# A change to a kernel

A Trainium2 kernel in raw Bass. Each change is traced through the code before it is run; then its result is given, and at the end why.

## The inputs

From the reference program:

~~~python
D_MODEL = 1024
BATCH = 1
SEQ = 256
DEPTH = 2
HEAD_DIM = 64
RET_HEADS = 4
RET_DK = 64
RET_DV = 128
DIL_HEADS = 4
SB_HEADS = 4
MIX_WIDTH = RET_HEADS * RET_DV + DIL_HEADS * HEAD_DIM + SB_HEADS * HEAD_DIM
IN_SIZES = (RET_HEADS * RET_DK, RET_HEADS * RET_DK, RET_HEADS * RET_DV, RET_HEADS * RET_DV,
            DIL_HEADS * HEAD_DIM, DIL_HEADS * HEAD_DIM, DIL_HEADS * HEAD_DIM,
            SB_HEADS * HEAD_DIM, SB_HEADS * HEAD_DIM, SB_HEADS * HEAD_DIM)
IN_WIDTH = sum(IN_SIZES)
D_FF = 2816
BLOCK = 128
RET_CHUNK = 128
WINDOWS = (128, 512, 2048)
DILATIONS = (1, 4, 16)
ROPE_THETA = 10000.0
ALPHA = (2.0 * DEPTH) ** 0.25
BETA = (8.0 * DEPTH) ** -0.25
LN_EPS = 1e-5
GN_EPS = 1e-6
FFN_RES = 0.5
N_MOD = 9
GRID_W = 64
CTX_LEN = 256
N_Q_HEADS = 8
N_KV_HEADS = 2
ATTN_WIDTH = N_Q_HEADS * HEAD_DIM
KV_WIDTH = N_KV_HEADS * HEAD_DIM
Q_BLOCK = 128
POOL_WINDOWS = (2, 4, 8, 16)
N_POOL_GROUPS = 4
POOL_GROUP_DIM = 128
CONV_WIDTH = D_MODEL
CONV_K = 3
def setup_inputs(seed=0):
    out = dict(first_inputs(seed))
    for name, value in second_inputs(seed + 1).items():
        if name != "x":
            out[name + "_2"] = value
    return out
def setup_inputs(seed=0):
    import zlib
    import numpy as np
    out = dict(_drawn_inputs(seed))
    spreads = {}
    factors = {'b_ada': 5.326,
     'ctx_2': 8.0,
     'c_ctx_2': 5.193,
     'b_mod_2': 8.0,
     'q_norm_g_2': 8.0,
     'k_norm_g_2': 8.0,
     'pool_scale_2': 8.0}
    for name, (base, spread) in spreads.items():
        noise = np.random.default_rng([zlib.crc32(name.encode()), seed]).standard_normal(out[name].shape)
        drawn = base * np.exp(spread * noise) if base else spread * noise
        out[name] = __import__('jax').numpy.asarray(drawn.astype(out[name].dtype))
    for name, factor in factors.items():
        out[name] = (out[name] * factor).astype(out[name].dtype)
    return out
~~~

## The kernel

This version passes the check below. Parts that the changes do not touch are left out, as marked.

~~~python
from contextlib import ExitStack
import numpy as np
import concourse.bass as bass
from concourse import mybir
F32 = mybir.dt.float32
R32 = mybir.dt.float32r
ALU = mybir.AluOpType
ACT = mybir.ActivationFunctionType
AX_X = mybir.AxisListType.X
P = 128
S = 256
TT = S // P
D = 1024
KC = D // P
# ... lines 15 to 17 left out
PAIRS = (TILES - 2) // 4
LAYERS = 2
HD = 64
RDV = 128
NH = 4
# ... lines 23 to 25 left out
EXPERTS = 16
CAP = 2 * S // EXPERTS
NEG = -1.0e30
ALPHA = (2.0 * LAYERS) ** 0.25
LN_EPS, GN_EPS, NORM_EPS = 1e-5, 1e-6, 1e-6
# ... lines 31 to 37 left out
JOBS_LAYER = 3 * PAIRS
assert FIRST_JOBS + LAYERS * JOBS_LAYER == JOBS
MIX_IN_USES = IN_W * D // (P * 2048)
MIX_USES = MIX_IN_USES + D * D // (P * 2048)
MIX_S = tuple(6 + u % 6 for u in range(MIX_IN_USES)) + (0, 1, 2, 6)
MIX_GROUPS = (3, 4, 5, 0, 1, 2)
# ... lines 44 to 49 stand in the diff
    def __init__(self, sem, names):
        self.s, self.names, self.next = sem, list(names), 0
    def at(self, name, inst=0):
        return inst * len(self.names) + self.names.index(name) + 1
    def sig(self, name):
        assert self.names[self.next] == name, (self.names[self.next], name)
        self.next = (self.next + 1) % len(self.names)
        return self.s
def stack_constants():
# ... lines 59 to 93 left out
    out["slot_no"] = np.tile((np.arange(P) % CAP + 1).astype(np.float32), (P, 1))
# ... lines 95 to 98 left out
            pool[g, lo:hi, q] += 1.0 / (hi - lo)
            pool[g, q, q] -= 1.0
# ... lines 101 to 106 stand in the diff
        def sb(name, shape):
            return ctx.enter_context(nc.sbuf_tensor(name, shape, F32))
        def sem(name):
            return ctx.enter_context(nc.semaphore(name))
        def steps(name, names):
            return Steps(sem(name), names)
        ds = bass.ds
# ... lines 114 to 119 left out
        W = sb("W", [P, SLOTS, 2048])
        tmp = sb("tmp", [P, TT, D])
        scr = sb("scr", [P, SCR])
        W_mod = sb("W_mod", [P, 2, 2048])
        x_tok = sb("x_tok", [P, TT, D])
# ... lines 125 to 133 stand in the diff
        first_row = [mod_out, mod_acc[:, 0:256]]
        cond = sb("cond", [P, JOBS, KC])
        cond_now = sb("cond_now", [P, KC, 32])
# ... lines 137 to 142 left out
        u_scale = sb("u_scale", [P, KC])
        u_shift = sb("u_shift", [P, KC])
# ... lines 145 to 147 left out
        stats = sb("stats", [P, 8, 6])
        mv = sb("mv", [P, 8, 2])
        rstd = sb("rstd", [P, 8])
# ... lines 151 to 157 stand in the diff
            n = int(np.prod(shape))
            v = of[:, at:at + n]
            names = "abcd"[:len(shape)]
            if len(shape) > 1:
                v = v.rearrange(f"p ({' '.join(names)}) -> p {' '.join(names)}", **dict(zip(names[:-1], shape)))
            return v
# ... lines 164 to 192 left out
        wm0, wm1 = W_mod[:, 0, :], W_mod[:, 1, :]
# ... lines 194 to 199 left out
        routeT = part(wm1, 800, 2, 32)
        slot_no = wm1[:, 880:1008]
# ... lines 202 to 210 left out
        xeT = carve(0, KC, EXPERTS * CAP)
        xe_now = carve(4096, KC, CAP)
# ... lines 213 to 218 stand in the diff
        sel = carve(6656, TT, EXPERTS * CAP)
        s_const = sem("constants_loaded")
        s_cvec = sem("conditions_loaded")
        pe_cols = sem("first_columns_in_psum")
# ... lines 223 to 228 stand in the diff
        bias_landed = sem("mod_bias_landed")
        odd_bias = sem("odd_mixer_bias_landed")
        zeroed = sem("zeroed")
# ... lines 232 to 245 left out
        pe_down = sem("pe_down")
        cols_landed = sem("shift_scale_landed")
        cols_ready = sem("scale_plus_one")
        rows_landed = sem("gate_landed")
# ... lines 250 to 257 left out
        tr_first = sem("uT_first_tile")
        pn_x = sem("x_tok_tiles")
# ... lines 260 to 272 left out
        m2_pe = steps("mix2_pe", "c0 c1 p00 p01 p10 p11 p02 p12 kT q pool0 pool1 S0 S1 grp0 grp1 T0 S2".split()
# ... lines 274 to 280 left out
        cv_pe = steps("conv_pe", [f"f{fb}" for fb in range(KC)] + ["out"])
        cv_act = steps("conv_act", [f"f{fb}" for fb in range(KC)])
# ... lines 283 to 292 stand in the diff
        LAYER_FILLS = [STEPS + 1] * 3 + [STEPS] * 3 + [3] + [2] * 5
        fills = [LAYERS * n for n in LAYER_FILLS]
        before = {}
        for phase, slots_, units in (("in", MIXIN_S, 1), ("out", MIXOUT_S, 1), ("moe0", range(SLOTS), 2 * EXPERTS),
                                     ("cin", range(SLOTS), 1), ("cout", range(4), 1),
# ... lines 298 to 307 stand in the diff
            def mod_bias_row(job, first=False):
                if not first:
                    sp.wait_ge(mod_taken, job)
# ... lines 311 to 365 left out
            for l in range(LAYERS):
# ... lines 367 to 370 left out
                for u in range(MIX_USES):
# ... lines 372 to 378 left out
                    elif s >= 6:
                        last = u - 6 if u < MIX_IN_USES else s
# ... lines 381 to 385 left out
                    else:
                        r0 = 256 * (u - MIX_IN_USES)
# ... lines 388 to 392 left out
            for g in (2, 0, 1, 3, 4):
# ... lines 394 to 397 left out
                sp.dma_start(part(W[:, s, :], 0, KC, 256),
                             A["w_mix_in"][:, 256 * g:256 * g + 256].rearrange("(k p) n -> p k n", p=P)
                             ).then_inc(landed[s], 16)
            def rows_of(w, s, g):
                sp.dma_start(part(W[:, s, :], 0, 2, D), w[256 * g:256 * g + 256, :].rearrange("(k p) n -> p k n", p=P)
                             ).then_inc(landed[s], 16)
            for g in range(4):
# ... lines 405 to 445 stand in the diff
            sp.wait_ge(s_out, 16 * TT)
        @block.gpsimd
        def _(pool):
            pool.memset(mod_bias[:, :], 0.0).then_inc(zeroed, 1)
            pool.dma_start(cvec[:, 0, :, :], A["cvec"]).then_inc(s_cvec, 16)
            def columns(s, row, need=None):
# ... lines 452 to 459 left out
                if s:
                    for n, dst in (("ln_g", gain_c), ("ln_b", bias_c)):
                        pool.dma_start(dst[:, :], A[n][s - 1:s, :].rearrange("a (k p) -> p (a k)", p=P)).then_inc(cols_landed, 16)
            def gate(s, row, need=None):
                if need is not None:
                    pool.wait_ge(mod_stored, need)
                pool.wait_ge(pn_x, s * 2 + 2)
# ... lines 467 to 472 stand in the diff
                    pool.wait_ge(x_biased, s - 1)
                pool.dma_start(gain_row[:, :], A["ln_g"][ds(s - 1, 1), :].to_broadcast([P, D])).then_inc(gain_landed, 16)
            def bias(s):
                pool.wait_ge(x_gained, s)
                pool.dma_start(gain_row[:, :], A["ln_b"][ds(s - 1, 1), :].to_broadcast([P, D])).then_inc(lnb_landed, 16)
# ... lines 478 to 511 left out
            for s in range(6, 10):
# ... lines 513 to 516 left out
                if s < 9:
# ... lines 518 to 523 stand in the diff
            ident = K["ident"]
            def mod_quarter(job, done, c, bank=6, first=None):
                if c == 0:
                    if first is None:
                        pe.wait_ge(mod_taken, job)
                    pe.wait_ge(cond_set, done + 1)
# ... lines 530 to 556 left out
            def turn_tile(ready, t):
                pe.wait_ge(pn_x, ready)
                for kc in range(KC):
                    c = P * (kc % 4)
                    ins = pe.transpose(psum[:, 4 + 2 * t + kc // 4, c:c + P], x_tok[:, t, P * kc:P * kc + P], ident[:, :])
                    if kc % 4 == 3:
                        ins.then_inc(tr_pe, 1)
# ... lines 564 to 572 stand in the diff
                f0 = 1 + l * (2 * TILES) + k * TILES
                def gate_up(t, i=0):
                    pe.wait_ge(lo_gu, f0 + i * 4 + (t + 1))
                    if t >= 2:
                        pe.wait_ge(dve_h, f0 + i * 4 + (t - 1))
                    for g in range(2):
                        for n, (w, u) in enumerate(((gu_hi, u_hi), (gu_lo, u_hi), (gu_hi, u_lo))):
                            if t == 0 and g == 0 and n == 2:
                                pe.wait_ge(u_low, l * 2 + (k + 1))
                            for kc in range(KC):
                                ins = pe.matmul(psum[:, 4 + t % 2, S * g:S * g + S], w[:, t % 2, g, kc, :],
                                                u[:, kc, :], start=(n == 0 and kc == 0),
                                                stop=(n == 2 and kc == KC - 1))
                    ins.then_inc(pe_gu, 1)
                def down(t, i=0):
                    pe.wait_ge(lo_d, f0 + i * 4 + (t + 1))
                    pe.wait_ge(dve_h, f0 + i * 4 + (t + 1))
                    for tt in range(TT):
                        for n, (h_, w) in enumerate(((h_hi, d_hi), (h_hi, d_lo), (h_lo, d_hi))):
                            for h in range(2):
                                ins = pe.matmul(psum[:, 2 * tt + h, :], h_[:, t % 2, P * tt:P * tt + P],
                                                w[:, t % 2, 512 * h:512 * h + 512], start=(t == 0 and n == 0),
                                                stop=(t == TILES - 1 and n == 2), skip_group_check=True)
                        if t == TILES - 1 and tt == 0:
                            ins.then_inc(acc_t0, 1)
                    ins.then_inc(pe_down, 1)
# ... lines 599 to 624 left out
            def mixer(l):
                def slot(u):
# ... lines 627 to 646 left out
                def scores(b):
                    kind, hb = ATT[b]
                    for hh in range(2):
                        q, k_ = qm[:, NH * kind + 2 * hb + hh, :], kT[:, 2 * kind + hb, :]
# ... lines 651 to 852 left out
            for b in range(2):
# ... lines 854 to 857 left out
                ins.then_inc(m2_pe.sig(f"yT{b}"), 1)
            pe.wait_ge(m2_act.s, m2_act.at("yT0"))
            pe.wait_ge(m2_dve.s, m2_dve.at("yT1"))
# ... lines 861 to 868 stand in the diff
                for t in range(TT):
                    ins = pe.transpose(psum[0:EXPERTS, 5, P * t:P * t + P], routeT[:, t, EXPERTS:2 * EXPERTS], ident[:, :])
                ins.then_inc(r_pe.sig("affT"), 1)
                pe.wait_ge(r_dve.s, r_dve.at("slot", layer))
                for t in range(TT):
                    ins = pe.transpose(psum[:, 5, EXPERTS * t:EXPERTS * t + EXPERTS], route[0:EXPERTS, 3, P * t:P * t + P],
                                       ident[0:EXPERTS, 0:EXPERTS])
                ins.then_inc(r_pe.sig("slotT"), 1)
# ... lines 877 to 924 stand in the diff
                        pe.wait_ge(r_act.s, r_act.at("s6", layer))
                        pe.wait_ge(r_dve.s, r_dve.at("s7", layer))
                    for tt in range(TT):
# ... lines 928 to 939 stand in the diff
            for fb in range(KC):
                if fb >= 2:
                    pe.wait_ge(cv_dve.s, cv_dve.at(f"f{fb - 2}"))
                for n in range(3):
# ... lines 944 to 947 left out
                    for kc in range(KC):
                        ins = pe.matmul(o, part(W[:, s, :], 0, KC, 256)[:, kc, P * (fb % 2):P * (fb % 2) + P], uT[:, kc, :],
                                        start=(kc == 0), stop=(kc == KC - 1))
# ... lines 951 to 958 stand in the diff
            copy = ACT.Identity
# ... lines 960 to 969 left out
            def turn_tiles(inst, s, split=False):
                act.wait_ge(tr_pe, inst * 4 + 3)
                for kc in range(KC // 2):
                    src = psum[:, 6, P * kc:P * kc + P]
                    ins = act.activation(uT[:, kc, P:S], src, copy, bias=u_shift[:, kc:kc + 1], scale=u_scale[:, kc:kc + 1])
                if split:
                    act.drain()
                    ins = act.activation(u_hi[:, 0:4, :], uT[:, 0:4, :], copy)
                ins.then_inc(tr_act, 1)
            def turn_first(inst, s):
                act.wait_ge(cols_ready, s + 1)
                for kc in range(KC):
                    if kc % 4 == 0:
# ... lines 983 to 989 stand in the diff
            def norm_turn(s, inst, split=False):
# ... lines 991 to 1009 left out
            def ffn(l, k, then=None):
# ... lines 1011 to 1018 left out
                def silu(t, i=0):
                    act.wait_ge(pe_gu, f0 + i * 4 + (t + 1))
                    if t >= 1:
                        act.wait_ge(dve_h, f0 + i * 4 + (t - 1))
                    act.activation(silu_g[:, t % 2, :], psum[:, 4 + t % 2, 0:S], ACT.Silu).then_inc(act_silu, 1)
# ... lines 1024 to 1129 left out
            for b in range(4):
# ... lines 1131 to 1133 left out
                for q in range(2):
                    kc = 2 * b + q
                    ins = act.activation(ctx_uT[:, kc, :], psum[:, 4 + b, S * q:S * q + S], copy, bias=ctx_mod[:, 0, kc:kc + 1],
                                         scale=ctx_mod[:, 1, kc:kc + 1])
# ... lines 1138 to 1169 left out
            for n in range(16):
# ... lines 1171 to 1178 left out
                act.wait_ge(m2_pe.s, m2_pe.at(f"T{n}"))
                act.activation(probT[:, n % 2, :], psum[:, 6 + n % 2, :], copy).then_inc(m2_act.sig(f"PT{n}"), 1)
            act.wait_ge(m2_pe.s, m2_pe.at("yT0"))
            act.activation(uT[:, 0:2, :], part(psum[:, 4, :], 0, 2, S), copy).then_inc(m2_act.sig("yT0"), 1)
# ... lines 1183 to 1213 stand in the diff
            for fb in range(KC):
                act.wait_ge(cv_pe.s, cv_pe.at(f"f{fb}"))
# ... lines 1216 to 1225 left out
        def _(dve):
            mul, add, sub = ALU.mult, ALU.add, ALU.subtract
# ... lines 1228 to 1272 left out
            def turn_tiles(inst, split=False):
                dve.wait_ge(tr_pe, inst * 4 + 4)
                for kc in range(KC // 2, KC):
# ... lines 1276 to 1282 stand in the diff
                if split:
                    dve.drain()
                    for h in (1, 0):
                        if h == 0:
                            dve.wait_ge(tr_act, inst + 2)
                        ks = slice(4 * h, 4 * h + 4)
                        ins = dve.tensor_tensor(u_lo[:, ks, :], uT[:, ks, :], u_hi[:, ks, :].bitcast(F32), sub)
                    ins.then_inc(u_low, 1)
            def times_gain(s):
                dve.wait_ge(gain_landed, s * 16)
                for t in range(TT):
                    ins = dve.tensor_tensor(x_tok[:, t, :], x_tok[:, t, :], gain_row[:, :], mul)
                ins.then_inc(x_gained, 1)
# ... lines 1296 to 1300 left out
            def norm(s, summed, alpha, res, eps, last=False):
# ... lines 1302 to 1348 left out
            def ffn(l, k, then=None):
# ... lines 1350 to 1371 left out
                with dve.Fori(0, PAIRS) as i:
                    for t in range(1, 5):
# ... lines 1374 to 1377 left out
                        done = l * JOBS_LAYER + i + 2 * PAIRS * k
# ... lines 1379 to 1441 left out
                        dve.scalar_tensor_tensor(a[:, 0:P], a[:, 0:P], 1.0, K["windows"][:, P:S], mul, mul, accum_out=d[:, 0:1])
                        ins = dve.scalar_tensor_tensor(a[:, P:3 * P], a[:, P:3 * P], 1.0, K["windows"][:, :], mul, mul,
                                                       accum_out=d[:, 1:2])
# ... lines 1445 to 1462 left out
                    dve.tensor_tensor(x[:, :, 0:P], x[:, :, 0:P], both(K["strict"][:, :], P), mul)
                    return dve.tensor_tensor(x[:, :, S:3 * P], x[:, :, S:3 * P], both(K["strict"][:, :], P), mul)
# ... lines 1465 to 1485 left out
                    dve.tensor_tensor(att[b % 2][:, :, 0:S], pair(b)[:, :, 0:S], K["decay"][:, h:h + 2, :], mul)
                    dve.tensor_tensor(att[b % 2][:, :, S:3 * P], pair(b)[:, :, S:3 * P], K["decay"][:, h:h + 2, 0:P], mul
                                      ).then_inc(m_dve.sig(f"r{b}"), 1)
# ... lines 1489 to 1642 left out
            dve.wait_ge(m2_pe.s, m2_pe.at("yT1"))
            dve.tensor_copy(uT[:, 2:4, :], part(psum[:, 5, :], 0, 2, S)).then_inc(m2_dve.sig("yT1"), 1)
            plus_bias(6)
            columns(7, (tr_act, 11))
            norm(6, ((acc_t0, 7), (m2_pe.s, m2_pe.at("out"))), ALPHA, None, NORM_EPS)
# ... lines 1648 to 1654 stand in the diff
                dve.reciprocal(den[:, 0:TT], den[:, 0:TT])
                dve.drain()
                gates = routeT[:, :, EXPERTS:2 * EXPERTS]
                dve.tensor_tensor(gates, gates, den[:, 0:TT].unsqueeze(2).to_broadcast([P, TT, EXPERTS]), mul
                                  ).then_inc(r_dve.sig("aff"), 1)
# ... lines 1660 to 1673 left out
                dve.tensor_tensor(route[X, 3, :], route[X, 3, :], route[X, 1, :], mul).then_inc(r_dve.sig("slot"), 1)
# ... lines 1675 to 1721 stand in the diff
            dve.drain()
# ... lines 1723 to 1734 left out
            columns(9, (tr_act, 13))
# ... lines 1736 to 1742 stand in the diff
    def cols(v):
# ... lines 1744 to 1775 left out
~~~

## The check

Each version is built for the chip and then run in the instruction-level simulator with its race detector on. The run must end, and the outputs must be finite and agree with the reference within bounds. A version can fail by a data race, a semaphore race, a deadlock, NaN or inf, wrong values, a read of memory that it has not written, or a refusal by the build. The simulator fills memory that was never written with NaN and refuses most reads of bytes that still belong to an earlier tile.

## Change 1, to the kernel above

~~~diff
--- before.py
+++ after.py
@@ -44,6 +44,8 @@
 MIX_BANK = (3, 3, 3, 1, 6)
 MIX_CHUNKS = {2: (0, 2), 6: (2, 8), 8: (8, 12), 10: (12, 16), 12: (16, 18)}
 SLOTS = 12
+SPARE = 6
+FEW = 2 * CAP
 UT_TURNS = [0, 1, 3, 4, 5, 7, 9, 10, 11, 12]
 ATT = [(DIL, 0), (STB, 0), (DIL, 1), (STB, 1), (RET, 0), (RET, 1)]
 class Steps:
@@ -101,6 +103,7 @@
     out["pool"] = pool.reshape(4, TT, P, S).transpose(2, 0, 1, 3).astype(np.float32)
     return out
 CONSTS = ("ident", "ones", "later", "strict", "decay", "windows", "closed", "rope1")
+MIXER_ONLY = ("later", "strict", "decay", "windows", "closed", "rope1")
 CONSTS2 = ("pool", "w_grp", "rope2", "qk_gain", "p_scale", "w_router", "conv_w", "slot_no")
 def build(nc, A, out):
     with ExitStack() as ctx:
@@ -125,9 +128,9 @@
         uT = sb("uT", [P, KC, S])
         y_tok = tmp
         first_mod = [W_mod[:, 0, :], W_mod[:, 1, :]] + [W[:, s, :] for s in (6, 7, 3, 4, 5)] + [W_mod[:, 0, :]]
-        gate_row = sb("gate_row", [P, D])
+        gate_att = sb("gate_att", [P, 2, D])
+        gate_row, att_0 = gate_att[:, 0, :], gate_att[:, 1, :]
         gain_row = sb("gain_row", [P, D])
-        att_0 = sb("att_0", [P, D])
         mod_acc = sb("mod_acc", [P, D])
         mod_bias = sb("mod_bias", [P, 256])
         mod_out = sb("mod_out", [P, 256])
@@ -151,7 +154,16 @@
         neg_max = sb("neg_max", [P, 2, 4])
         den = sb("den", [P, 16])
         key_max = sb("key_max", [P, 16])
-        K = {n: sb("k_" + n, list(A[n].shape)) for n in CONSTS}
+        K = {n: sb("k_" + n, list(A[n].shape)) for n in CONSTS if n not in MIXER_ONLY}
+        k_mixer = sb("k_mixer", [P, 2048])
+        at = 0
+        for n in MIXER_ONLY:
+            size = int(np.prod(A[n].shape[1:]))
+            K[n] = k_mixer[:, at:at + size]
+            at += size
+        assert at == 2048
+        K["decay"] = K["decay"].rearrange("p (h s) -> p h s", h=NH)
+        K["rope1"] = K["rope1"].rearrange("p (n t k) -> p n t k", n=4, t=TT)
         qm = sb("qm", [P, 12, S])
         psum = ctx.enter_context(nc.psum_tensor("psum", [P, 8, 512], F32))
         def part(of, at, *shape):
@@ -213,6 +225,9 @@
         e_silu = carve(4352, S)
         e_h = carve(4608, S)
         e_hT = carve(4864, 2, P)
+        spare = [k_mixer[:, :], wm0, part(qm[:, :, :].rearrange("p a b -> p (a b)"), 0, 2048),
+                 gate_att[:, :, :].rearrange("p a d -> p (a d)"), tmp[:, :, :].rearrange("p a b -> p (a b)"),
+                 uT[:, :, :].rearrange("p a b -> p (a b)")]
         R = carve(5120, D)
         G_now = carve(6144, TT, P)
         GT = carve(6400, S)
@@ -223,6 +238,7 @@
         s_const2 = sem("constants2_loaded")
         s_x = sem("x_loaded")
         landed = [sem(f"landed{s}") for s in range(SLOTS)]
+        spare_landed = [sem(f"spare_landed{s}") for s in range(SPARE)]
         first_landed = [sem(f"first_mod_landed{c}") for c in range(8)]
         mod_landed = [sem(f"mod_landed{s}") for s in range(2)]
         mod_freed = [sem(f"mod_freed{s}") for s in range(2)]
@@ -283,10 +299,13 @@
         cv_dve = steps("conv_dve", [f"f{fb}" for fb in range(KC)])
         r_pe = steps("router_pe", ["logits", "affT", "slotT"] + [f"g{k}" for k in range(KC)] + [f"s{k}" for k in range(KC)])
         r_act = steps("router_act", ["exp"] + [f"{a}{k}" for a in "gs" for k in (0, 2, 4, 6)])
-        r_dve = steps("router_dve", ["max", "aff", "slot", "sel"] + [f"{a}{k}" for a in "gs" for k in (1, 3, 5, 7)])
-        e_pe = steps("expert_pe", [f"k{k}" for k in range(KC)] + ["gT", "hT"] + [f"d{q}" for q in range(4)] + ["out"])
+        r_dve = steps("router_dve", ["max", "aff", "slot", "sel"] + [f"g{k}" for k in (1, 3, 5, 7)] + ["rest"]
+                      + [f"s{k}" for k in (1, 3, 5, 7)])
+        e_pe = steps("expert_pe", [f"k{k}" for k in range(KC)] + ["gT", "hT"] + [f"d{q}" for q in range(4)])
+        e_out = sem("expert_output_added")
+        e_set = sem("expert_tokens_and_gates_set")
         e_act = steps("expert_act", ["silu", "hT", "R"])
-        e_dve = steps("expert_dve", ["xG", "h", "gT", "R"])
+        e_dve = steps("expert_dve", ["h", "gT", "R"])
         FFN_TILES = 2 * LAYERS * TILES
         MIXIN_S, MIXOUT_S = (7, 0, 6, 1, 2), (3, 4, 5, 8)
         STEPS = 2 * PAIRS + 1
@@ -298,10 +317,13 @@
                                      ("moe1", range(SLOTS), 2 * EXPERTS)):
             for s in slots_:
                 before[phase, s] = fills[s]
-                fills[s] += units
-        def slot_landed(phase, s, e=0):
-            units = 2 * e + 2 if phase.startswith("moe") else 1
-            return 16 * before[phase, s] + 16 * units
+                fills[s] += units - (2 if phase.startswith("moe") and KC - SPARE <= s < KC else 0)
+        def ring_slot(b):
+            return (b - SPARE) % KC
+        def slot_landed(phase, s):
+            return 16 * before[phase, s] + 16 * (2 if phase.startswith("moe") else 1)
+        def expert_landed(layer, s, e, first):
+            return e * 32 + (slot_landed(f"moe{layer}", s) - (32 if KC - SPARE <= s < KC and not first else 0))
         block = ctx.enter_context(nc.Block())
         @block.sync
         def _(sp):
@@ -405,41 +427,74 @@
                 if g == 3:
                     sp.wait_ge(pe_down, 1 + FFN_TILES)
                 rows_of(A["w_mix_out"], MIXOUT_S[g], g)
-            def expert_slot(layer, e, s):
-                if s < KC:
-                    for n, w in enumerate((A["w_exp_gate"], A["w_exp_up"])):
-                        sp.dma_start(W[:, s, D * n:D * n + D], w[layer, ds(e, 1), P * s:P * s + P, :]
-                                     .rearrange("a p n -> p (a n)")).then_inc(landed[s], 16)
+            def gate_up_block(layer, e, b, to, done):
+                for n, w in enumerate((A["w_exp_gate"], A["w_exp_up"])):
+                    sp.dma_start(to[:, D * n:D * n + D], w[layer, ds(e, 1), P * b:P * b + P, :]
+                                 .rearrange("a p n -> p (a n)")).then_inc(done, 16)
+            def down_block(layer, e, q):
+                sp.dma_start(part(W[:, KC + q, :], 0, 2, D), A["w_exp_down"][layer, ds(e, 1), 256 * q:256 * q + 256, :]
+                             .rearrange("a (k p) n -> p (a k) n", p=P)).then_inc(landed[KC + q], 32)
+            def first_slots(layer, waits):
+                for s, (sem_, n) in waits:
+                    sp.wait_ge(sem_, n)
+                    if s < KC:
+                        gate_up_block(layer, 0, s, W[:, s, :], landed[s])
+                    else:
+                        down_block(layer, 0, s - KC)
+            def spare_slots(layer, waits):
+                for b, (sem_, n) in waits:
+                    sp.wait_ge(sem_, n)
+                    gate_up_block(layer, 1, b, spare[b], spare_landed[b])
+            def ring_block(layer, e, b, used, E):
+                sp.wait_ge(e_pe.s, e_pe.at(f"k{used}", E))
+                s = ring_slot(b)
+                gate_up_block(layer, e, b, W[:, s, :], landed[s])
+            def ring_down(layer, e, q, E):
+                sp.wait_ge(e_pe.s, e_pe.at(f"d{q}", E))
+                down_block(layer, e, q)
+            def expert_stream(layer):
+                E0 = EXPERTS * layer
+                for b in range(SPARE, KC):
+                    ring_block(layer, 1, b, b - SPARE, E0)
+                for b in range(SPARE):
+                    ring_block(layer, 2, b, b + KC - SPARE, E0)
+                for q in range(4):
+                    ring_down(layer, 1, q, E0)
+                for b in range(SPARE, KC):
+                    ring_block(layer, 2, b, b, E0 + 1)
+                for q in range(4):
+                    ring_down(layer, 2, q, E0 + 1)
+                with sp.Fori(3, EXPERTS) as e:
+                    for b in range(KC):
+                        ring_block(layer, e, b, b, e + (E0 - 1))
+                    for q in range(4):
+                        ring_down(layer, e, q, e + (E0 - 1))
+            def m2_done(name):
+                return m2_pe.s, m2_pe.at(name)
+            def late_spares(layer):
+                spare_slots(layer, [(b, (pn_x, 2 * (6 + 2 * layer) + 4)) for b in (3, 4)] + [(5, (r_pe.s, r_pe.at("logits", layer)))])
+            first_slots(0, [(s, (pe_down, 1 + FFN_TILES)) for s in (9, 10, 11)])
+            first_slots(0, [(s, m2_done("p12")) for s in MIXIN_S])
+            spare_slots(0, [(0, m2_done("p12")), (1, m2_done("pool1")), (2, m2_done("S15"))])
+            first_slots(0, [(s, m2_done("out")) for s in MIXOUT_S])
+            late_spares(0)
+            expert_stream(0)
+            for u in range(12):
+                if u < KC:
+                    sp.wait_ge(e_pe.s, e_pe.at(f"k{(u + SPARE) % KC}", EXPERTS - 1))
                 else:
-                    r0 = 256 * (s - KC)
-                    sp.dma_start(part(W[:, s, :], 0, 2, D), A["w_exp_down"][layer, ds(e, 1), r0:r0 + 256, :]
-                                 .rearrange("a (k p) n -> p (a k) n", p=P)).then_inc(landed[s], 32)
-            def slot_use(s):
-                return f"k{s}" if s < KC else f"d{s - KC}"
-            def expert_stream(layer, first_wait):
-                for s in first_wait:
-                    sem_, n = first_wait[s]
-                    sp.wait_ge(sem_, n)
-                    expert_slot(layer, 0, s)
-                with sp.Fori(1, EXPERTS) as e:
-                    for s in range(SLOTS):
-                        sp.wait_ge(e_pe.s, e_pe.at(slot_use(s), e + (EXPERTS * layer - 1)))
-                        expert_slot(layer, e, s)
-            free = {s: (pe_down, 1 + FFN_TILES) for s in (9, 10, 11)}
-            free |= {s: (m2_pe.s, m2_pe.at("p12")) for s in MIXIN_S}
-            free |= {s: (m2_pe.s, m2_pe.at("out")) for s in MIXOUT_S}
-            expert_stream(0, dict(sorted(free.items(), key=lambda f: f[1][1] if f[1][0] is m2_pe.s else -1)))
-            for u in range(12):
-                sp.wait_ge(e_pe.s, e_pe.at(slot_use(u), EXPERTS - 1))
+                    sp.wait_ge(e_pe.s, e_pe.at(f"d{u - KC}", EXPERTS - 1))
                 c0 = D * (u % 3) + 256 * (u // 3)
                 sp.dma_start(part(W[:, u, :], 0, KC, 256), A["w_conv_in"][:, c0:c0 + 256]
                              .rearrange("(k p) n -> p k n", p=P)).then_inc(landed[u], 16)
             for s in range(4):
                 sp.wait_ge(cv_pe.s, cv_pe.at(f"f{2 * (s // 3) + 1}"))
                 rows_of(A["w_conv_out"], s, s)
-            free = {s: (cv_pe.s, cv_pe.at(f"f{2 * (s // 3) + 1}")) for s in range(4, SLOTS)}
-            free |= {s: (cv_pe.s, cv_pe.at("out")) for s in range(4)}
-            expert_stream(1, free)
+            first_slots(1, [(s, (cv_pe.s, cv_pe.at(f"f{2 * (s // 3) + 1}"))) for s in range(4, SLOTS)])
+            spare_slots(1, [(b, (e_pe.s, e_pe.at(f"k{b}", 1))) for b in range(3)])
+            first_slots(1, [(s, (cv_pe.s, cv_pe.at("out"))) for s in range(4)])
+            late_spares(1)
+            expert_stream(1)
             for t in range(TT):
                 sp.wait_ge(pn_x, 2 + 2 * 9 + t + 1)
                 sp.dma_start(out[P * t:P * t + P, :], x_tok[:, t, :]).then_inc(s_out, 16)
@@ -467,6 +522,8 @@
                 pool.wait_ge(zeroed, 3)
                 if s in (1, 4):
                     pool.wait_ge(m_dve.s, m_dve.at("rot0", s // 3))
+                if s in (7, 9):
+                    pool.wait_ge(e_pe.s, e_pe.at("k3", EXPERTS * (s // 2 - 3) + 1))
                 pool.dma_start(gate_row[:, :], mod_rows[ds(row, 1), :].to_broadcast([P, D])).then_inc(rows_landed, 16)
             def gain(s):
                 if s > 1:
@@ -518,6 +575,7 @@
                     columns(s + 1, row + 3)
                 bias(s)
             gain(10)
+            pool.wait_ge(e_pe.s, e_pe.at("k1", EXPERTS + 1))
             pool.dma_start(bias_late, A["ln_b"][9:10, :].to_broadcast([P, D])).then_inc(lnb_late, 16)
         @block.tensor
         def _(pe):
@@ -564,9 +622,12 @@
             def turn_tiles(first):
                 for t in range(TT):
                     turn_tile(first + t, t)
+            def turned_first(inst, kc):
+                if kc % 2 == 0:
+                    pe.wait_ge(tr_first, 4 * UT_TURNS.index(inst) + kc // 2 + 1)
             def turned(inst):
                 if inst in UT_TURNS:
-                    pe.wait_ge(tr_first, 1 + UT_TURNS.index(inst))
+                    pe.wait_ge(tr_first, 4 * UT_TURNS.index(inst) + 4)
                 pe.wait_ge(tr_act, inst + 2)
                 pe.wait_ge(tr_dve, inst + 2)
             def ffn(l, k):
@@ -861,8 +922,13 @@
             times_rows(uT, lambda u: in_slot("out", MIXOUT_S[u])).then_inc(m2_pe.sig("out"), 1)
             def experts(layer):
                 for t in range(TT):
+                    turn_tile(15 + 4 * layer + t, t)
+                    if t:
+                        turned(10 + 2 * layer)
                     for kc in range(KC):
-                        ins = pe.matmul(psum[:, 4, EXPERTS * t:EXPERTS * t + EXPERTS], uT[:, kc, P * t:P * t + P],
+                        if t == 0:
+                            turned_first(10 + 2 * layer, kc)
+                        ins = pe.matmul(psum[:, 0, EXPERTS * t:EXPERTS * t + EXPERTS], uT[:, kc, P * t:P * t + P],
                                         part(w_router[:, layer, :], 0, KC, EXPERTS)[:, kc, :], start=(kc == 0), stop=(kc == KC - 1))
                 ins.then_inc(r_pe.sig("logits"), 1)
                 pe.wait_ge(r_dve.s, r_dve.at("aff", layer))
@@ -877,48 +943,56 @@
                 pe.wait_ge(r_dve.s, r_dve.at("sel", layer))
                 for kc in range(KC):
                     for t in range(TT):
-                        ins = pe.matmul(psum[:, kc, 0:P], x_tok[:, t, P * kc:P * kc + P], sel[:, t, 0:P],
+                        ins = pe.matmul(psum[:, kc, 0:FEW], x_tok[:, t, P * kc:P * kc + P], sel[:, t, 0:FEW],
                                         start=(t == 0), stop=(t == TT - 1))
                     ins.then_inc(r_pe.sig(f"g{kc}"), 1)
                 pe.wait_ge(r_act.s, r_act.at("g6", layer))
                 pe.wait_ge(r_dve.s, r_dve.at("g7", layer))
-                def expert(e, first):
-                    E = e + EXPERTS * layer
-                    pe.wait_ge(e_dve.s, e_dve.at("xG", E))
-                    for kc in range(KC):
-                        pe.wait_ge(landed[kc], e * 32 + slot_landed(f"moe{layer}", kc))
-                        w = part(W[:, kc, :], 0, 2, 4, 256)
+                def gate_up(e, first=False, extra=False):
+                    pe.wait_ge(e_set, e + (EXPERTS * layer + 1))
+                    for b in range(KC):
+                        if extra and b < SPARE:
+                            pe.wait_ge(spare_landed[b], 32 * layer + 32)
+                            w = part(spare[b], 0, 2, 4, 256)
+                        else:
+                            s = b if first else ring_slot(b)
+                            pe.wait_ge(landed[s], expert_landed(layer, s, e, first))
+                            w = part(W[:, s, :], 0, 2, 4, 256)
                         for q in range(4):
                             ins = pe.matmul(psum[32 * q:32 * q + 32, 4, :].rearrange("p (g n) -> p g n", g=2),
-                                            xe_now[:, kc, :], w[:, :, q, :], start=(kc == 0), stop=(kc == KC - 1),
+                                            xe_now[:, b, :], w[:, :, q, :], start=(b == 0), stop=(b == KC - 1),
                                             skip_group_check=True)
-                        ins.then_inc(e_pe.sig(f"k{kc}"), 1)
+                        ins.then_inc(e_pe.sig(f"k{b}"), 1)
+                def gates_turned():
                     for t in range(TT):
                         ins = pe.transpose(psum[:, 7, P * t:P * t + P], G_now[:, t, :], ident[:, :])
                     ins.then_inc(e_pe.sig("gT"), 1)
-                    if first:
-                        for kc in range(KC):
-                            if kc >= 4:
-                                pe.wait_ge(*((r_dve.s, r_dve.at(f"s{kc - 4}", layer)) if kc % 2 else (r_act.s, r_act.at(f"s{kc - 4}", layer))))
-                            for t in range(TT):
-                                ins = pe.matmul(psum[:, kc % 4, 0:3 * P], x_tok[:, t, P * kc:P * kc + P], sel[:, t, P:4 * P],
-                                                start=(t == 0), stop=(t == TT - 1))
-                            ins.then_inc(r_pe.sig(f"s{kc}"), 1)
-                    pe.wait_ge(e_dve.s, e_dve.at("h", E))
+                def gather_rest(kc):
+                    if kc >= 4:
+                        pe.wait_ge(*((r_dve.s, r_dve.at(f"s{kc - 4}", layer)) if kc % 2 else (r_act.s, r_act.at(f"s{kc - 4}", layer))))
+                    for t in range(TT):
+                        ins = pe.matmul(psum[:, kc % 4, FEW:512], x_tok[:, t, P * kc:P * kc + P], sel[:, t, FEW:512],
+                                        start=(t == 0), stop=(t == TT - 1))
+                    ins.then_inc(r_pe.sig(f"s{kc}"), 1)
+                def hidden_turned(e):
+                    pe.wait_ge(e_dve.s, e_dve.at("h", e + EXPERTS * layer))
                     for j in range(2):
                         ins = pe.transpose(psum[:, 5, P * j:P * j + P], e_h[:, P * j:P * j + P], ident[:, :])
                     ins.then_inc(e_pe.sig("hT"), 1)
-                    pe.wait_ge(e_act.s, e_act.at("hT", E))
+                def down(e, first=False):
+                    pe.wait_ge(e_act.s, e_act.at("hT", e + EXPERTS * layer))
                     for c in range(KC):
                         s = KC + c // 2
                         if c % 2 == 0:
-                            pe.wait_ge(landed[s], e * 32 + slot_landed(f"moe{layer}", s))
+                            pe.wait_ge(landed[s], expert_landed(layer, s, e, first))
                         for q in range(4):
                             ins = pe.matmul(psum[32 * q:32 * q + 32, 6, 0:256], e_hT[:, c % 2, 32 * (c // 2):32 * (c // 2) + 32],
                                             part(W[:, s, :], 0, 2, D)[:, c % 2, 256 * q:256 * q + 256],
                                             start=(c == 0), stop=(c == KC - 1), skip_group_check=True)
                         if c % 2:
                             ins.then_inc(e_pe.sig(f"d{c // 2}"), 1)
+                def added(e, first=False):
+                    E = e + EXPERTS * layer
                     pe.wait_ge(e_act.s, e_act.at("R", E))
                     pe.wait_ge(e_dve.s, e_dve.at("R", E))
                     if first:
@@ -928,12 +1002,27 @@
                         for h in range(2):
                             ins = pe.matmul(psum[:, 2 * tt + h, :], GT[:, P * tt:P * tt + P], R[:, 512 * h:512 * h + 512],
                                             start=first, stop=True, skip_group_check=True)
-                    ins.then_inc(e_pe.sig("out"), 1)
-                expert(0, True)
-                with pe.Fori(1, EXPERTS) as e:
-                    expert(e, False)
-            turn_tiles(15)
-            turned(10)
+                    ins.then_inc(e_out, 1)
+                def expert_end(e):
+                    gates_turned()
+                    hidden_turned(e)
+                    down(e)
+                    added(e)
+                gate_up(0, first=True)
+                gates_turned()
+                pe.wait_ge(r_dve.s, r_dve.at("rest", layer))
+                gather_rest(0)
+                hidden_turned(0)
+                gather_rest(1)
+                down(0, first=True)
+                for kc in range(2, KC):
+                    gather_rest(kc)
+                gate_up(1, extra=True)
+                added(0, first=True)
+                expert_end(1)
+                with pe.Fori(2, EXPERTS) as e:
+                    gate_up(e)
+                    expert_end(e)
             experts(0)
             turn_tiles(17)
             turned(11)
@@ -951,8 +1040,6 @@
                 ins.then_inc(cv_pe.sig(f"f{fb}"), 1)
             pe.wait_ge(cv_dve.s, cv_dve.at("f7"))
             times_rows(conv_yT, lambda u: in_slot("cout", u)).then_inc(cv_pe.sig("out"), 1)
-            turn_tiles(19)
-            turned(12)
             experts(1)
         @block.scalar
         def _(act):
@@ -983,7 +1070,8 @@
                         act.wait_ge(tr_pe, inst * 4 + kc // 4 + 1)
                     src = psum[:, 4 + kc // 4, P * (kc % 4):P * (kc % 4) + P]
                     ins = act.activation(uT[:, kc, 0:P], src, copy, bias=u_shift[:, kc:kc + 1], scale=u_scale[:, kc:kc + 1])
-                ins.then_inc(tr_first, 1)
+                    if kc % 2:
+                        ins.then_inc(tr_first, 1)
             def root(s, t):
                 act.wait_ge(pn_var, 2 * s + t + 1)
                 act.activation(rstd[:, t:t + 1], inv[:, t:t + 1], ACT.Sqrt).then_inc(pn_sqrt, 1)
@@ -1183,31 +1271,39 @@
             def experts(layer):
                 act.wait_ge(r_dve.s, r_dve.at("max", layer))
                 for t in range(TT):
-                    ins = act.activation(routeT[:, t, EXPERTS:2 * EXPERTS], psum[:, 4, EXPERTS * t:EXPERTS * t + EXPERTS], ACT.Exp,
+                    ins = act.activation(routeT[:, t, EXPERTS:2 * EXPERTS], psum[:, 0, EXPERTS * t:EXPERTS * t + EXPERTS], ACT.Exp,
                                          bias=neg_max[:, 0, t:t + 1], accum_out=den[:, t:t + 1])
                 ins.then_inc(r_act.sig("exp"), 1)
                 for kc in (0, 2, 4, 6):
                     act.wait_ge(r_pe.s, r_pe.at(f"g{kc}", layer))
-                    act.activation(xeT[:, kc, 0:P], psum[:, kc, 0:P], copy, bias=u_shift[:, kc:kc + 1], scale=u_scale[:, kc:kc + 1]
+                    act.activation(xeT[:, kc, 0:FEW], psum[:, kc, 0:FEW], copy, bias=u_shift[:, kc:kc + 1], scale=u_scale[:, kc:kc + 1]
                                    ).then_inc(r_act.sig(f"g{kc}"), 1)
-                def expert(e, first):
-                    E = e + EXPERTS * layer
+                def silu(E):
                     act.wait_ge(e_pe.s, e_pe.at("k7", E))
                     act.activation(e_silu[:, :], psum[:, 4, 0:256], ACT.Silu).then_inc(e_act.sig("silu"), 1)
-                    if first:
-                        for kc in (0, 2, 4, 6):
-                            act.wait_ge(r_pe.s, r_pe.at(f"s{kc}", layer))
-                            act.activation(xeT[:, kc, P:4 * P], psum[:, kc % 4, 0:3 * P], copy, bias=u_shift[:, kc:kc + 1],
-                                           scale=u_scale[:, kc:kc + 1]).then_inc(r_act.sig(f"s{kc}"), 1)
+                def rest_out(kc):
+                    act.wait_ge(r_pe.s, r_pe.at(f"s{kc}", layer))
+                    act.activation(xeT[:, kc, FEW:512], psum[:, kc % 4, FEW:512], copy, bias=u_shift[:, kc:kc + 1],
+                                   scale=u_scale[:, kc:kc + 1]).then_inc(r_act.sig(f"s{kc}"), 1)
+                def hidden_out(E):
                     act.wait_ge(e_pe.s, e_pe.at("hT", E))
                     act.activation(e_hT[:, :, :], part(psum[:, 5, :], 0, 4, P)[:, 0:2, :], copy).then_inc(e_act.sig("hT"), 1)
+                def rows_out(E):
                     act.wait_ge(e_pe.s, e_pe.at("d3", E))
                     for q in range(2):
                         ins = act.activation(R[32 * q:32 * q + 32, 256 * q:256 * q + 256], psum[32 * q:32 * q + 32, 6, 0:256], copy)
                     ins.then_inc(e_act.sig("R"), 1)
-                expert(0, True)
+                silu(EXPERTS * layer)
+                hidden_out(EXPERTS * layer)
+                rest_out(0)
+                rows_out(EXPERTS * layer)
+                for kc in (2, 4, 6):
+                    rest_out(kc)
                 with act.Fori(1, EXPERTS) as e:
-                    expert(e, False)
+                    E = e + EXPERTS * layer
+                    silu(E)
+                    hidden_out(E)
+                    rows_out(E)
             norm_turn(7, 10)
             experts(0)
             norm_turn(8, 11)
@@ -1276,7 +1372,7 @@
                     src = psum[:, 7, P * (kc % 4):P * (kc % 4) + P]
                     ins = dve.tensor_scalar(uT[:, kc, P:S], src, u_scale[:, kc:kc + 1], u_shift[:, kc:kc + 1], mul, add)
                 if split:
-                    dve.wait_ge(tr_first, 1 + UT_TURNS.index(inst))
+                    dve.wait_ge(tr_first, 4 * UT_TURNS.index(inst) + 4)
                     dve.drain()
                     ins = dve.tensor_copy(u_hi[:, 4:8, :], uT[:, 4:8, :])
                 ins.then_inc(tr_dve, 1)
@@ -1648,7 +1744,7 @@
             def experts(layer):
                 X = slice(0, EXPERTS)
                 dve.wait_ge(r_pe.s, r_pe.at("logits", layer))
-                dve.tensor_reduce(neg_max[:, 0, 0:TT], part(psum[:, 4, :], 0, 32, EXPERTS)[:, 0:TT, :], AX_X, ALU.max, negate=True
+                dve.tensor_reduce(neg_max[:, 0, 0:TT], part(psum[:, 0, :], 0, 32, EXPERTS)[:, 0:TT, :], AX_X, ALU.max, negate=True
                                   ).then_inc(r_dve.sig("max"), 1)
                 dve.memset(R[:, :], 0.0)
                 dve.wait_ge(r_act.s, r_act.at("exp", layer))
@@ -1675,47 +1771,64 @@
                 dve.wait_ge(r_pe.s, r_pe.at("slotT", layer))
                 dve.tensor_copy(routeT[:, :, 0:EXPERTS], part(psum[:, 5, :], 0, 32, EXPERTS)[:, 0:TT, :])
                 dve.drain()
-                for t in range(TT):
-                    ins = dve.tensor_tensor(part(sel[:, t, :], 0, EXPERTS, CAP), routeT[:, t, X].unsqueeze(2).to_broadcast([P, EXPERTS, CAP]),
-                                            slot_no[:, 0:CAP].unsqueeze(1).to_broadcast([P, EXPERTS, CAP]), ALU.is_equal)
-                ins.then_inc(r_dve.sig("sel"), 1)
+                def selected(e0, n):
+                    for t in range(TT):
+                        ins = dve.tensor_tensor(part(sel[:, t, :], e0 * CAP, n, CAP),
+                                                routeT[:, t, e0:e0 + n].unsqueeze(2).to_broadcast([P, n, CAP]),
+                                                slot_no[:, 0:CAP].unsqueeze(1).to_broadcast([P, n, CAP]), ALU.is_equal)
+                    return ins
+                selected(0, FEW // CAP).then_inc(r_dve.sig("sel"), 1)
                 for kc in (1, 3, 5, 7):
                     dve.wait_ge(r_pe.s, r_pe.at(f"g{kc}", layer))
-                    dve.tensor_scalar(xeT[:, kc, 0:P], psum[:, kc, 0:P], u_scale[:, kc:kc + 1], u_shift[:, kc:kc + 1], mul, add
+                    dve.tensor_scalar(xeT[:, kc, 0:FEW], psum[:, kc, 0:FEW], u_scale[:, kc:kc + 1], u_shift[:, kc:kc + 1], mul, add
                                       ).then_inc(r_dve.sig(f"g{kc}"), 1)
                 dve.wait_ge(r_act.s, r_act.at("g6", layer))
                 dve.drain()
-                def expert(e, first):
-                    E = e + EXPERTS * layer
+                def tokens_and_gates(e):
                     dve.tensor_copy(xe_now[:, :, :], xeT[:, :, ds(e * CAP, CAP)])
                     for t in range(TT):
                         ins = dve.tensor_scalar(G_now[:, t, :], slot_no[:, :], routeT[:, t, ds(e, 1)], routeT[:, t, ds(e + EXPERTS, 1)],
                                                 ALU.is_equal, mul)
-                    ins.then_inc(e_dve.sig("xG"), 1)
+                    ins.then_inc(e_set, 1)
+                def hidden_and_gates(E):
                     dve.wait_ge(e_act.s, e_act.at("silu", E))
                     dve.tensor_tensor(e_h[:, :], e_silu[:, :], psum[:, 4, 256:512], mul).then_inc(e_dve.sig("h"), 1)
                     dve.wait_ge(e_pe.s, e_pe.at("gT", E))
                     dve.tensor_copy(GT[:, :], psum[:, 7, 0:S]).then_inc(e_dve.sig("gT"), 1)
-                    if first:
-                        for kc in (1, 3, 5, 7):
-                            dve.wait_ge(r_pe.s, r_pe.at(f"s{kc}", layer))
-                            dve.tensor_scalar(xeT[:, kc, P:4 * P], psum[:, kc % 4, 0:3 * P], u_scale[:, kc:kc + 1],
-                                              u_shift[:, kc:kc + 1], mul, add).then_inc(r_dve.sig(f"s{kc}"), 1)
-                        dve.wait_ge(r_act.s, r_act.at("s6", layer))
-                        dve.drain()
-                        times_gain(7 + 2 * layer)
+                def rest_out(kc):
+                    dve.wait_ge(r_pe.s, r_pe.at(f"s{kc}", layer))
+                    dve.tensor_scalar(xeT[:, kc, FEW:512], psum[:, kc % 4, FEW:512], u_scale[:, kc:kc + 1],
+                                      u_shift[:, kc:kc + 1], mul, add).then_inc(r_dve.sig(f"s{kc}"), 1)
+                def rows_out(E):
                     dve.wait_ge(e_pe.s, e_pe.at("d3", E))
                     for q in (2, 3):
                         ins = dve.tensor_copy(R[32 * q:32 * q + 32, 256 * q:256 * q + 256], psum[32 * q:32 * q + 32, 6, 0:256])
                     ins.then_inc(e_dve.sig("R"), 1)
-                expert(0, True)
+                tokens_and_gates(0)
+                selected(FEW // CAP, EXPERTS - FEW // CAP).then_inc(r_dve.sig("rest"), 1)
+                hidden_and_gates(EXPERTS * layer)
+                tokens_and_gates(1)
+                rest_out(1)
+                rows_out(EXPERTS * layer)
+                for kc in (3, 5, 7):
+                    rest_out(kc)
+                dve.wait_ge(r_act.s, r_act.at("s6", layer))
+                dve.drain()
+                times_gain(7 + 2 * layer)
+                hidden_and_gates(EXPERTS * layer + 1)
+                rows_out(EXPERTS * layer + 1)
+                tokens_and_gates(2)
+                hidden_and_gates(EXPERTS * layer + 2)
+                rows_out(EXPERTS * layer + 2)
                 plus_bias(7 + 2 * layer)
-                with dve.Fori(1, EXPERTS) as e:
-                    expert(e, False)
+                with dve.Fori(3, EXPERTS) as e:
+                    tokens_and_gates(e)
+                    hidden_and_gates(e + EXPERTS * layer)
+                    rows_out(e + EXPERTS * layer)
             turn_tiles(10)
             experts(0)
             columns(8)
-            norm(7, ((e_pe.s, e_pe.at("out", EXPERTS - 1)),) * 2, ALPHA, None, NORM_EPS)
+            norm(7, ((e_out, EXPERTS),) * 2, ALPHA, None, NORM_EPS)
             turn_tiles(11)
             times_gain(8)
             dve.memset(conv_s[:, :, 0:S + 2:S + 1], 0.0)
@@ -1736,7 +1849,7 @@
             norm(8, ((acc_t0, 8), (cv_pe.s, cv_pe.at("out"))), ALPHA, None, NORM_EPS)
             turn_tiles(12)
             experts(1)
-            norm(9, ((e_pe.s, e_pe.at("out", 2 * EXPERTS - 1)),) * 2, ALPHA, None, NORM_EPS, last=True)
+            norm(9, ((e_out, 2 * EXPERTS),) * 2, ALPHA, None, NORM_EPS, last=True)
 def kernel(**inputs):
     import concourse.bacc as bacc
     from concourse.bass_utils import run_bass_kernel_spmd as run
~~~

### Trace

1. Hunks, in order.
 - SPARE = 6 and FEW = 2 * CAP = 64 appear.
 - att_0 and gate_row become halves of gate_att.
 - Six constants become slices of k_mixer.
 - Six spare buffers of 2048 floats are named: k_mixer, wm0, qm, gate_att, tmp, uT. Each gets a spare_landed semaphore.
 - Step lists change: r_dve gains "rest"; e_pe loses "out"; e_dve loses "xG"; e_out and e_set are plain semaphores.
 - Landing counts, SP streaming, pool waits for gate_row and bias_late, tr_first (four per turn), logits in bank 0, and the PE/ACT/DVE expert orders are rewritten.

2. Operands and space. k_mixer replaces tensors that `assert at == 2048` sums up; gate_att replaces two of the same size. SBUF does not grow. `part(spare[b], 0, 2, 4, 256)` needs 2048 floats: gate_att 2·1024, tmp 2·1024, uT 8·256, qm cut to 2048 of 3072, wm0 2048. All are F32 in SBUF, legal as moving operands. decay and rope1 get their dimensions back, windows and strict are used two-dimensionally. How the omitted lines index "later" and "closed" cannot be seen.

3. Do step names agree with issue order? r_dve: max, aff, slot, sel, g1..g7, rest, s1..s7. DVE issues selected(0,2) as sel, the four g, tokens_and_gates(0) on e_set, "rest", then s1, s3, s5, s7. e_dve per expert is h, gT, R. e_act is silu, hT, R, with rest_out(0) between on r_act. e_pe is k0..k7, gT, hT, d0..d3 for every expert; gather_rest signals r_pe. Every list ends a pass at index 0, so the `sig` asserts hold inside the Fori bodies.

4. tr_first. turn_first signals at kc 1, 3, 5, 7, four per call. Inst 10 has index 7, so `turned` waits 32 and turned_first waits 29..32 at kc 0, 2, 4, 6. Pair kc//2 is covered by the count before its matmuls. The DVE split wait is scaled the same way. Any tr_first wait in omitted lines is unseen.

5. Logits. PE turns tile 0 at pn_x 15 (= 2 + 2·6 + 1), runs tile 0 logits into bank 0, then turns tile 1 at 16. Is bank 0 still being read by norm(6)? The `psum[:, 2 * tt + h, :]` layout gives tile 0 banks 0 and 1, and pn_x 15 says its normalised tile is out. Layer 1 uses 19. Can it hang? turn_first needs only tr_pe from tile 0 and cols_ready; tile 1's turn follows without needing the tile 0 logits' readers. The second group's start clears bits in bank 0 only after the first is complete. ACT and DVE read bank 0 after "logits", and the gather into bank 0 follows "aff" and "sel".

6. Weight ring. ring_slot(b) = (b-6) mod 8. Expert 1 blocks 6, 7 go to slots 0, 1 after k0, k1 of expert 0. Expert 2 blocks 0..5 go to slots 2..7 after k2..k7 of expert 0; `b + KC - SPARE` gives exactly that. Expert 2 blocks 6, 7 reuse slots 0, 1 after k6, k7 of expert 1. From expert 3, block b waits for k{b} of e-1, same slot. Expert 15 likewise.
 Counts above base: slot 0 at e=1 waits 64 with two loads of 32 done; slot 2 at e=2 waits 64+32-32 = 64, again two loads. At e=15, slot 2 waits 480 with 15 loads. fills subtracts 2 units on slots 2..7, matching. Down slots get 32 per expert, unchanged. A later load in one slot starts after the wait on the earlier one, so full counts cannot be mixed as the Trainium skill's DMA page warns for transfers in flight on one semaphore.

7. Convolution loads. Slot u < 8 waits for k{(u+6)%8} of expert 15, the block that sat there: slot 0 → block 6, slot 2 → block 0. Correct.

8. Expert buffers at the first overlap. DVE writes xe_now and G_now for expert 1 after waiting gT of expert 0, which follows k7 on PE; the Trainium skill's TensorE page has matmuls finishing in program order. xeT columns 32:64 are covered by FEW = 64. Expert 2 onwards reads after `dve.wait_ge(r_act.s, r_act.at("s6", layer))` and a drain.
 GT for expert 1 is written after gT(1), which PE issues after added(0) has read GT. R for expert 1 is written after d3(1), after added(0). e_h and e_silu change only after k7(1), later than hidden_turned(0). Bank 4 is rewritten by gate_up(1) after PE waited h(0); bank 7 after e_set 2, issued behind the GT copy; bank 6 after R(0).

9. Banks 0..3. gather_rest(kc) uses bank kc % 4, columns 64..511, with the wait on s{kc-4} from the right engine: even ACT, odd DVE. Is there a cycle? gather_rest(6) needs s2 from ACT, issued after rows_out(0), needing d3(0), already issued. gather_rest(7) needs s3, after DVE rows_out(0), the same. added(0) waits s6 and s7 before its start=True.

10. x_tok. times_gain(7) runs after s7 and s6, so every gather has read x_tok. Its gain DMA may sit behind gate(7) on the pool queue, and gate(7) now waits k3 of expert 1. PE reaches that k3 with e_set 2, signalled before times_gain, and loaded spares; no cycle. plus_bias(7) moves after expert 2 and nothing in the loop reads x_tok.

11. Spares against other users. gate_att and tmp load at pn_x 16 (layer 1: 20), after the norm that read them. gate(7) and gate(9) wait k3 at instances 1 and 17, which follow the spare's landing; gate(8) waits pn_x 18, after expert 1. uT loads after "logits", its last reader; norm(7) waits e_out 16 before rewriting tmp, with uT later still. bias_late waits k1 at 17, the spare in wm0. k_mixer loads after p12 of the second mixer, wm0 after pool1, qm after S15.
 Layer 1's first three wait on k{b} of instance 1, in SP order behind f7. Whether convolution buffers or later code use qm, wm0 or k_mixer stands in left-out lines; no printed line shows such a use.

12. spare_landed waits 32·layer + 32: 32, then 64, with two 16s per load. e_out ends at 16 and 32, as the norms wait.

13. Weighing. No printed line yields a fault. The riskiest access is the expert-1 load into gate_att beside gate_row's reload; `pool.wait_ge(e_pe.s, e_pe.at("k3", EXPERTS * (s // 2 - 3) + 1))` closes it. What remains is unseen aliasing of qm or wm0, which would be a data race. The forecast is a pass.

Verdict before the run: it passes the check (chance of passing: 77 in 100).

### Result

The version passed the check. It also gave the right result on a Trainium2 chip.

## Why change 1 passed

A near version failed with a data race:

~~~text
RaceCondition: Single-core race (core 0)
WRITE(gate_att) without proper synchronization with prior op WRITE(gate_att) that updates gate_landed to 112, but this WRITE only waited on gate_landed >= 96. Both are SDMA packets (numbered per (queue, engine) ring, over the whole run, in the order their producers registered them): prior is packets on SWDGE queue 0 (qPoolDynamic) engines 0,1,2,3,4,5,6,7,8,9,10,11,12,13,14,15 (#61 on engine 0); current is packets on HWDGE queue of SP (qSPDynamicHW) engines 0,1,2,3,4,5,6,7,8,9,10,11,12,13,14,15 (#349 on engine 0): different DMA queues, and nothing but a waited semaphore orders packets across qu [cut]
[cut]
~~~

From that version to this one (the hunks that bear on the fault; 3 others are left out):

~~~diff
--- before.py
+++ after.py
@@ -226,5 +226,6 @@
         e_h = carve(4608, S)
         e_hT = carve(4864, 2, P)
-        spare = [k_mixer[:, :], gate_att[:, :, :].rearrange("p a d -> p (a d)"), wm0, part(qm[:, :, :].rearrange("p a b -> p (a b)"), 0, 2048), tmp[:, :, :].rearrange("p a b -> p (a b)"),
+        spare = [k_mixer[:, :], wm0, part(qm[:, :, :].rearrange("p a b -> p (a b)"), 0, 2048),
+                 gate_att[:, :, :].rearrange("p a d -> p (a d)"), tmp[:, :, :].rearrange("p a b -> p (a b)"),
                  uT[:, :, :].rearrange("p a b -> p (a b)")]
         R = carve(5120, D)
@@ -472,8 +473,8 @@
                 return m2_pe.s, m2_pe.at(name)
             def late_spares(layer):
-                spare_slots(layer, [(4, (pn_x, 2 * (6 + 2 * layer) + 4)), (5, (r_pe.s, r_pe.at("logits", layer)))])
+                spare_slots(layer, [(b, (pn_x, 2 * (6 + 2 * layer) + 4)) for b in (3, 4)] + [(5, (r_pe.s, r_pe.at("logits", layer)))])
             first_slots(0, [(s, (pe_down, 1 + FFN_TILES)) for s in (9, 10, 11)])
             first_slots(0, [(s, m2_done("p12")) for s in MIXIN_S])
-            spare_slots(0, [(0, m2_done("p12")), (1, m2_done("grp1")), (2, m2_done("pool1")), (3, m2_done("S15"))])
+            spare_slots(0, [(0, m2_done("p12")), (1, m2_done("pool1")), (2, m2_done("S15"))])
             first_slots(0, [(s, m2_done("out")) for s in MIXOUT_S])
             late_spares(0)
@@ -522,4 +523,6 @@
                 if s in (1, 4):
                     pool.wait_ge(m_dve.s, m_dve.at("rot0", s // 3))
+                if s in (7, 9):
+                    pool.wait_ge(e_pe.s, e_pe.at("k3", EXPERTS * (s // 2 - 3) + 1))
                 pool.dma_start(gate_row[:, :], mod_rows[ds(row, 1), :].to_broadcast([P, D])).then_inc(rows_landed, 16)
             def gain(s):
~~~

The easiest place to break is `gate_att`, which holds `gate_row` and `att_0` and also receives expert 1's block 3. Two lines bracket the spare's life. `late_spares` loads it only at `2 * (6 + 2 * layer) + 4`, that is pn_x 16 and 20, when both tiles of norms 6 and 8 are out and their gate rows have been used. The pool then reloads `gate_row` for s 7 and 9 only after `e_pe.at("k3", EXPERTS * (s // 2 - 3) + 1)`, instances 1 and 17, when block 3 has been consumed.

In the near version `gate_att` was spare 1, loaded in layer 0 behind `m2_done("grp1")`. The message has an SP write reach it knowing `gate_landed` only at 96, while a pool write raises that semaphore to 112. At 16 per gate, 112 is the seventh; counted from s 0, that is likely `gate(6)`, which norm 6 still needs. Nothing ties grp1 to that landing. The near version also lacked the k3 wait, so `gate(7)`, released at pn_x 16, was not held behind that spare's reader by any printed wait (not run separately).

The deciding rule, from the message and the DMA page: only a waited semaphore orders transfers on different queues.

The trace in hindsight. Step 11 decided it: it puts the `gate_att` load at pn_x 16 and 20 and the reloads behind k3 at instances 1 and 17, both recounted as right; step 13 names that access and its closing line. Step 11 left later use of qm, wm0 and k_mixer to left-out lines, step 4 left other tr_first waits, and step 2 left the indexing of "later" and "closed". Step 10's place of the gain DMA behind `gate(7)` was a guess. The clean simulator run settles these doubts for the checker; on the chip only the right result was reported.

To carry over. When a weight prefetch borrows a buffer that another DMA queue reloads, check both ends: the prefetch must wait for the last use of every earlier load, including one not yet landed, and the next reload must wait for the matmul that consumes the prefetch.
